# A change to a kernel

A Trainium2 kernel in Tile. Each change is traced through the code before it is run; then its result is given, and at the end why.

## The inputs

From the reference program:

~~~python
D_MODEL = 1024
BATCH = 1
SEQ = 256
DEPTH = 2
GRID_W = 64
CTX_LEN = 256
D_MIX = D_MODEL
HEAD_DIM = 64
POOL_GROUPS = 4
POOL_WINDOWS = (2, 4, 8, 16)
POOL_DIM = D_MIX // 4
POOL_GROUP_DIM = POOL_DIM // POOL_GROUPS
NA_HEADS = (D_MIX - POOL_DIM) // 2 // HEAD_DIM
NA_DIM = NA_HEADS * HEAD_DIM
NA_KH = 8
NA_KW = 16
RET_HEADS = (D_MIX - POOL_DIM - NA_DIM) // HEAD_DIM
RET_DIM = RET_HEADS * HEAD_DIM
RET_CHUNK = 128
D_FF = 2816
CONV_W = 3
ROPE_BASE = 10000.0
ROT_QUARTER = HEAD_DIM // 4
EPS = 1e-6
NEG_INF = -1e30
IN_SIZES = (POOL_DIM, NA_DIM, NA_DIM, NA_DIM, RET_DIM, RET_DIM, RET_DIM, RET_DIM)
IN_DIM = sum(IN_SIZES)
SPLIT_POINTS = tuple(int(s) for s in np.cumsum(IN_SIZES)[:-1])
GROUP_WIDTH = D_MODEL // 2
GROUP_HEADS = GROUP_WIDTH // HEAD_DIM
RW_HEADS = GROUP_HEADS
RW_DIM = GROUP_WIDTH
DECAY_LORA = 64
AAA_LORA = 64
GATE_LORA = 128
RW_GN_EPS = 64e-5
MLA_HEADS = GROUP_HEADS
MLA_NOPE = HEAD_DIM
MLA_ROPE = HEAD_DIM // 2
MLA_V = HEAD_DIM
TOP_K = 2
def setup_inputs(seed=0):
    out = dict(first_inputs(seed))
    for name, value in second_inputs(seed + 1).items():
        if name != "x":
            out[name + "_2"] = value
    return out
def setup_inputs(seed=0):
    import zlib
    import numpy as np
    out = dict(_drawn_inputs(seed))
    spreads = {}
    factors = {'na_rpb': 5.777, 'ret_gn_g': 3.933, 'mla_qnorm_0_2': 3.989, 'rw_lnx_b_0_2': 2.743}
    for name, (base, spread) in spreads.items():
        noise = np.random.default_rng([zlib.crc32(name.encode()), seed]).standard_normal(out[name].shape)
        drawn = base * np.exp(spread * noise) if base else spread * noise
        out[name] = __import__('jax').numpy.asarray(drawn.astype(out[name].dtype))
    for name, factor in factors.items():
        out[name] = (out[name] * factor).astype(out[name].dtype)
    return out
~~~

## The kernel

This version passes the check below. Parts that the changes do not touch are left out, as marked.

~~~python
from contextlib import ExitStack
import numpy as np
import concourse.bass as bass
import concourse.tile as tile
from concourse import mybir
from concourse._compat import with_exitstack
F32 = mybir.dt.float32
F32R = mybir.dt.float32r
AF = mybir.ActivationFunctionType
OP = mybir.AluOpType
AX = mybir.AxisListType
PSUM = bass.MemoryType.PSUM
P = 128
D = 1024
KT = 8
S = 256
DFF = 2816
# ... lines 18 to 23 stand in the diff
B0_AHEAD = {"removal": 30, "decays": 60}
VECS = (
    ("c", 8), ("c_ctx", 8), ("b_mod", 96), ("norm1_g", 16), ("pool_scale", 4), ("ret_gn_g", 6),
    ("norm2_g", 16), ("conv_w", 264), ("conv_b", 88), ("final_g", 8),
    ("norm_mix_0_2", 8), ("shift_mu_0_2", 14), ("rw_w0_0_2", 4), ("rw_a0_0_2", 4), ("rw_kk_0_2", 4),
    ("rw_ka_0_2", 4), ("rw_rk_0_2", 4), ("rw_lnx_g_0_2", 4), ("rw_lnx_b_0_2", 4), ("mla_qnorm_0_2", 2),
    ("mla_kvnorm_0_2", 1), ("norm_ffn_0_2", 8), ("norm_mix_1_2", 8), ("norm_ffn_1_2", 8), ("final_norm_2", 8),
)
VOFF = {}
_o = 0
for _n, _c in VECS:
    VOFF[_n] = _o
    _o += _c
NVEC = _o
def _const_parts():
# ... lines 39 to 41 left out
    out["ident"] = np.eye(P, dtype=f)
# ... lines 43 to 49 left out
    for g, w in enumerate((2, 4, 8, 16)):
# ... lines 51 to 67 left out
    pos = np.arange(S)
    ar = (pos // 64).astype(f)[None] * inv[:, None]
    ac = (pos % 64).astype(f)[None] * inv[:, None]
# ... lines 71 to 83 left out
    sel = np.zeros((P, 8), f)
    for g in range(4):
        sel[32 * g, 2 * g] = 1.0
        sel[32 * g + 2, 2 * g] = 1.0
        sel[32 * g + 1, 2 * g + 1] = 1.0
        sel[32 * g + 3, 2 * g + 1] = 1.0
    out["msel"] = sel
# ... lines 91 to 103 left out
    ang = pos.astype(f)[None] * (f(10000.0) ** (-np.arange(0, 32, 2, dtype=f) / f(32))).astype(f)[:, None]
    out["cosM"] = np.tile(np.cos(ang).astype(f), (8, 1))
    out["sinM"] = np.tile(np.sin(ang).astype(f), (8, 1))
    ang = pos.astype(f)[None] * (f(10000.0) ** (-np.arange(0, 64, 2, dtype=f) / f(64))).astype(f)[:, None]
# ... lines 108 to 118 left out
    out["iota"] = np.tile(np.arange(P, dtype=f), (P, 1))
# ... lines 120 to 125 left out
GROUPS = {
    "com": ("ident", "mean", "blk"),
# ... lines 128 to 130 left out
    "M": ("supper", "ones", "iota", "elow"),
# ... lines 132 to 134 left out
class Rwkv:
    def __init__(self, b, r, k, v, wa, gd, w2a2, g2):
        self.b, self.nc, self.mp = b, b.nc, b.mp
# ... lines 138 to 140 left out
    def X(self, tag):
        return self.b.mk(self.mp, [P, 4, P], F32, tag)
    def padded(self, dst, src, g, ts):
        for par in range(2):
            rows = slice(64 * par, 64 * par + 64)
            self.nc.gpsimd.tensor_copy(dst[rows, par::2], src[rows, 2 * g:2 * g + 2, ts])
    def mm(self, o, l, r):
        self.nc.tensor.matmul(o, l, r, start=True, stop=True)
    def each(self, fn):
        ps = self.b.smps()
# ... lines 151 to 153 left out
    def decays(self):
# ... lines 155 to 157 left out
        sg, a, cum, e0, em = [self.T4(t) for t in ("sg", "a", "cum", "e0", "em")]
        for j in range(4):
# ... lines 160 to 164 left out
            nc.vector.tensor_tensor_scan(cum[:, j], b.c("seg"), sg[:, j], 0.0, op0=OP.mult, op1=OP.add)
        c0 = float(np.exp(-0.5))
        e1 = sg
        nc.vector.tensor_tensor(flat(e1), flat(cum), flat(sg), op=OP.subtract)
        nc.scalar.activation(flat(e0), flat(cum), AF.Exp, scale=-c0)
        nc.scalar.activation(flat(em), flat(cum), AF.Exp, scale=c0)
        nc.scalar.activation(flat(e1), flat(e1), AF.Exp, scale=-c0)
        self.el = b.mk(self.mp, [P, 4, 4], F32, "el")
        nc.vector.tensor_copy(self.el, e0[:, :, 63::64])
        self.a, self.cum, self.e0, self.e1, self.em = a, cum, e0, e1, em
    def removal(self):
        nc, b = self.nc, self.b
        TT = nc.vector.tensor_tensor
        k = self.k
        kn = self.kn = self.T4("kn")
# ... lines 180 to 186 left out
    def keys(self):
        nc, b = self.nc, self.b
        TT = nc.vector.tensor_tensor
        k, a, kn = self.k, self.a, self.kn
# ... lines 191 to 197 left out
        TT(flat(bb), flat(kn), flat(a), op=OP.mult)
        TT(flat(bb), flat(bb), flat(self.em), op=OP.mult)
        TT(flat(kd), flat(kn), flat(self.e1), op=OP.mult)
        self.bb, self.kd = bb, kd
    def blocks(self):
        nc, b, mp = self.nc, self.b, self.mp
# ... lines 204 to 211 left out
        for tt in range(2):
# ... lines 213 to 228 left out
        nc, b, mp = self.nc, self.b, self.mp
        TT = nc.vector.tensor_tensor
# ... lines 231 to 249 left out
        TT = nc.vector.tensor_tensor
        r, k, v = self.r, self.k, self.v
        kb, bon = self.em, self.cum
        TT(flat(bon), flat(r), flat(k), op=OP.mult)
        TT(flat(kb), flat(k), flat(self.em), op=OP.mult)
        TT(flat(r), flat(r), flat(self.e0), op=OP.mult)
# ... lines 256 to 273 left out
    def group(self, g, yt):
        nc, b, mp = self.nc, self.b, self.mp
        TT = nc.vector.tensor_tensor
        mm, each = self.mm, self.each
# ... lines 278 to 281 left out
        X = lambda tag: self.X(tag + str(g))
# ... lines 283 to 286 left out
        for tt in range(2):
# ... lines 288 to 294 left out
                    nc.tensor.transpose(ps[:, i * P:i * P + P], src[:, 2 * g + i, ts], b.c("ident"))
# ... lines 296 to 343 left out
            for c in range(2):
                cs = slice(64 * c, 64 * c + 64)
                ch = 2 * tt + c
# ... lines 347 to 366 left out
                if ch < 3:
                    s3 = sp[:, :P].rearrange("p (j v) -> p j v", j=2)
                    if ch:
                        TT(sg_, s3, sg_, op=OP.add)
                        s3 = sg_
# ... lines 372 to 375 left out
    def finish(self, j, yt):
# ... lines 377 to 386 left out
class Build:
    def __init__(self, ctx, tc, I, taps=None, upto=None):
        self.ctx, self.tc, self.nc, self.I = ctx, tc, tc.nc, I
# ... lines 390 to 396 left out
        self.cs = {}
# ... lines 398 to 400 left out
    def mk(self, pool, shape, dt=F32, tag=None, bufs=None):
        self.n += 1
        kw = {} if bufs is None else {"bufs": bufs}
        return pool.tile(shape, dt, name=f"{tag}_{self.n}", tag=tag, **kw)
    def psum(self, bufs):
        self.px = ExitStack()
        self.psb = bufs
        self.ps = self.px.enter_context(self.tc.tile_pool(name=f"ps{bufs[0]}", bufs=1, space=PSUM, reuse_waits="tile"))
    def mmps(self):
        return self.mk(self.ps, [P, 512], F32, "mm", self.psb[0])
    def smps(self):
        return self.mk(self.ps, [P, 512], F32, "sm", self.psb[1])
    def t2k(self):
        return self.mk(self.wk, [P, 512], F32, "t2k", self.nt2k)
    def c(self, name):
        return self.cs[name]
# ... lines 417 to 426 left out
    def v(self, name, i, n=1):
        o = VOFF[name]
        return self.V[:, o + i:o + i + n]
# ... lines 430 to 435 left out
        nc.vector.tensor_tensor(dl, src, dh.bitcast(F32), op=OP.subtract)
    def load_w(self, src, kt, cols):
        units = []
        for k0, w3, kn in self.load_f(src, kt, cols):
            sub = self.sub
            nsub = -(-kn // (sub // cols))
            st = -(-kn // nsub)
            for s0 in range(0, kn, st):
                sn = min(st, kn - s0)
                wh = self.mk(self.wp, [P, sub], F32R, "wh", self.wbufs[1])
                wl = self.mk(self.wp, [P, sub], F32R, "wl", self.wbufs[1])
                r = lambda t: t[:, :sn * cols].rearrange("p (k c) -> p k c", k=sn)
                self.split(r(wh), r(wl), w3[:, s0:s0 + sn])
                units.append((k0 + s0, sn, r(wh), r(wl)))
        return units
    def load_f(self, src, kt, cols):
        step = min(kt, self.slot // cols)
        for k0 in range(0, kt, step):
            kn = min(step, kt - k0)
# ... lines 455 to 458 left out
    def mm3(self, out, lh, ll, rh, rl, first, last):
        nc = self.nc
        nc.tensor.matmul(out, lh, rh, start=first, stop=False)
        nc.tensor.matmul(out, lh, rl, start=False, stop=False)
        nc.tensor.matmul(out, ll, rh, start=False, stop=last)
    def fm(self, units, c0, act, t0, n, M=P):
        ah, al = act
        ps = self.mmps()
        ks = [(k0 + i, wh[:, i, c0:c0 + M], wl[:, i, c0:c0 + M]) for k0, kn, wh, wl in units for i in range(kn)]
        for i, (k, wh, wl) in enumerate(ks):
            self.mm3(ps[:M, :n], wh, wl, ah[:, k, t0:t0 + n], al[:, k, t0:t0 + n], i == 0, i == len(ks) - 1)
        return ps
    def side(self, ws, act, ns):
        ah, al = act
        ps = [self.mmps() for _ in ws]
        ks = [[(k0 + i, wh[:, i], wl[:, i]) for k0, kn, wh, wl in w for i in range(kn)] for w in ws]
        for i in range(len(ks[0])):
            for o, n, kw in zip(ps, ns, ks):
                k, wh, wl = kw[i]
                self.mm3(o[:, :n], wh, wl, ah[:, k, :n], al[:, k, :n], i == 0, i == len(kw) - 1)
        return ps
    def tm(self, units, c0, n, act, t0):
        ah, al = act
        ps = self.mmps()
        ks = [(k0 + i, wh[:, i, c0:c0 + n], wl[:, i, c0:c0 + n]) for k0, kn, wh, wl in units for i in range(kn)]
        for i, (k, wh, wl) in enumerate(ks):
            self.mm3(ps[:, :n], ah[:, k, t0:t0 + P], al[:, k, t0:t0 + P], wh, wl, i == 0, i == len(ks) - 1)
        return ps
    def rstd(self, src, kts, n, ones, eps, lead=None):
# ... lines 488 to 490 left out
        ps = self.smps()
# ... lines 492 to 516 left out
        ps, out = self.smps(), self.smps()
# ... lines 518 to 533 left out
            self.nc.tensor.matmul(out[:, t * P:t * P + P], cols[:, t:t + 1].to_broadcast([P, P]), self.c("ident"),
                                  start=True, stop=True)
    def first_rstd(self, h):
        nc = self.nc
        ps = self.smps()
# ... lines 539 to 543 left out
        nc.scalar.activation(r, ps, AF.Sqrt, bias=self.eps)
        nc.vector.reciprocal(r, r)
        return r
    def modnorm(self, h, act, streams, gs, sh, rs=None, first=None):
        nc = self.nc
        n = S * len(streams)
        rs = rs if rs is not None else self.rstd(h, KT, n, self.c("mean"), self.eps)
        ah, al = act
        for k in range(KT):
# ... lines 553 to 555 left out
            for i, s in enumerate(streams):
                sl = slice(i * S, i * S + S)
# ... lines 558 to 590 left out
    def mods(self, l, chunks, plain=()):
        nc = self.nc
        for g0 in range(0, len(chunks), 4):
# ... lines 594 to 596 left out
            for gi, ch in enumerate(grp):
                src = self.I["w_mod"][l, ch]
# ... lines 599 to 621 left out
        for ch in chunks:
# ... lines 623 to 643 left out
        for _ in range(n):
# ... lines 645 to 651 left out
        for _ in g:
# ... lines 653 to 697 left out
                nc.tensor.transpose(pt[:, k * P:k * P + P], pr[:, k * P:k * P + P], self.c("ident"))
# ... lines 699 to 709 left out
        nc, I = self.nc, self.I
# ... lines 711 to 745 left out
    def retention(self, l, hp, rq, rk, rv, gate, ns):
# ... lines 747 to 749 left out
        for par in range(2):
# ... lines 751 to 754 left out
            for s in range(ns):
                A = self.mk(self.wk, [P, 4, S], F32, "t4k", 3)
                vts = []
                for ks in ((0, 1) if s == 0 else (1,)):
                    ps = self.smps()
                    for kt in range(2):
                        k0 = ks * S + kt * P
# ... lines 762 to 777 left out
        ps = self.smps()
# ... lines 779 to 794 left out
    def neighborhood(self, l, hp, naq, nak, nav, out, ns):
        nc, I = self.nc, self.I
        raw = self.mk(self.wk, [P, 2, 2, 4, 64], F32, "t4k", 3)
        src = I["rpb"]
# ... lines 799 to 807 left out
        for par in range(2):
# ... lines 809 to 814 left out
            for s in range(ns):
                scs = []
                nk = 4 if s == 0 else 2
                for qt in range(2):
                    q0 = s * S + qt * P
                    ps = self.smps()
                    k0 = 0 if s == 0 else S
# ... lines 822 to 829 left out
    def layer_a(self, l):
        nc, tc, I = self.nc, self.tc, self.I
        ns = 2 if l == 0 else 1
        N = 2 * S
        NX = ns * S
# ... lines 835 to 840 left out
        rs = self.first_rstd(h) if l == 0 else self.rstd(h, KT, N, self.c("mean"), self.eps)
# ... lines 842 to 859 left out
        first = [self.load_w(wq[i], KT, P) for i in lead]
# ... lines 861 to 864 left out
        mp = mx.enter_context(tc.tile_pool(name=f"mix{l}", bufs=1, reuse_waits="tile"))
# ... lines 866 to 885 left out
        first = dict(zip(lead, self.side(first, act, [{0: NX, 6: NX, 12: NX}.get(i, N) for i in lead])))
        pairs = [qk[:2], qk[2:]]
        def pool():
            with tc.tile_pool(name=f"p{l}", bufs=1, reuse_waits="tile") as pp:
# ... lines 890 to 903 left out
        def keep(hp):
# ... lines 905 to 915 left out
            nc.scalar.activation(gate, feat(12 + hp, NX)[:, :NX], AF.Silu)
# ... lines 917 to 930 left out
        for ft in range(KT):
            w = self.load_w(I["w_out"][l, ft], KT, P)
# ... lines 933 to 936 left out
        first = [self.load_w(w_up[i], KT, P) for i in (0, NF, 1)]
        gs, sh = self.gains(l, 1, "norm2_g")
        self.modnorm(h, act, tuple(range(ns)), gs, sh)
        first = self.side(first, act, (NX,) * 3)
# ... lines 941 to 945 left out
        def up(i):
            ps = first.pop(0) if first else self.fm(self.load_w(w_up[i], KT, P), 0, act, 0, NX)
            return self.conv(l, ps, i, ns)
        for half in range(2):
            for f in range(HT):
                j = half * HT + f
                a = up(j)
                nc.scalar.activation(a[:, :NX], a[:, :NX], AF.Silu)
# ... lines 954 to 958 left out
            for ft in range(0, KT, 2):
                ws = [self.load_w(I["w_down"][l, ft + i][:, half * HT:(half + 1) * HT], HT, P) for i in range(2)]
                ps = self.side(ws, (gh, gl), (NX, NX)) if ft == 0 else (self.fm(w, 0, (gh, gl), 0, NX) for w in ws)
                for i, p in enumerate(ps):
# ... lines 963 to 965 left out
        rs = self.leave() if l else None
        ex.close()
        return rs
    def conv(self, l, ps, f, ns):
        nc = self.nc
        n = ns * S
        u = self.t2k()
        wv = lambda j: self.v("conv_w", (l * 3 + j) * 44 + f)
        nc.scalar.activation(u[:, :n], ps[:, :n], AF.Identity, bias=self.v("conv_b", l * 44 + f), scale=wv(1))
        u3 = u[:, :n].rearrange("p (s t) -> p s t", s=ns)
        p3 = ps[:, :n].rearrange("p (s t) -> p s t", s=ns)
        nc.vector.scalar_tensor_tensor(u3[:, :, 1:], p3[:, :, :S - 1], wv(0), u3[:, :, 1:], op0=OP.mult, op1=OP.add)
        nc.vector.scalar_tensor_tensor(u3[:, :, :S - 1], p3[:, :, 1:], wv(2), u3[:, :, :S - 1], op0=OP.mult, op1=OP.add)
        return u
    def residual(self, l, ft, ps, base, ns):
        for s in range(ns):
            sl = slice(s * S, s * S + S)
            self.nc.vector.scalar_tensor_tensor(self.h[:, ft, sl], ps[:, sl], self.mod[l][s][:, base + ft:base + ft + 1],
                                                self.h[:, ft, sl], op0=OP.mult, op1=OP.add)
    def weights(self, pool_ctx, name, bufs, slot=1536, sub=1536, side=None):
        self.slot, self.sub = slot, sub
        self.wp = pool_ctx.enter_context(self.tc.tile_pool(name=name, bufs=2, side=side, reuse_waits="tile"))
# ... lines 988 to 999 left out
        nc, I = self.nc, self.I
# ... lines 1001 to 1003 left out
    def block1(self):
        nc, I = self.nc, self.I
# ... lines 1006 to 1014 left out
        src = I["decays"]
        nc.gpsimd.dma_start(out=self.lg, in_=bass.AP(tensor=src.tensor, offset=src.offset, ap=[[0, P], [1, 24]]))
# ... lines 1017 to 1019 left out
        nc.vector.tensor_scalar(self.lgb, self.lg, float(S), None, op0=OP.mult)
        self.mods_setup()
        rs = self.layer_a(0)
        if self.upto != "a0":
            rs, enter = self.layer_a(1)
            return rs, enter, bx
        bx.close()
    def leave(self):
        nc = self.nc
        ps = self.smps()
        r = self.mk(self.wk, [P, 8], F32, "rs", 1)
        total = self.mk(self.wk, [P, 2 * S], F32, "ssq", 1)
        h = self.h
        for k in range(KT):
            sq = self.t2k()
            hk = self.h[:, k, :S]
            nc.scalar.activation(sq[:, :S], hk, AF.Square)
            nc.scalar.activation(sq[:, S:], hk, AF.Square, scale=self.v("final_g", k))
# ... lines 1038 to 1041 left out
            elif k < KT - 2:
                nc.gpsimd.tensor_tensor(total, total, sq, op=OP.add)
# ... lines 1044 to 1047 left out
        r1, r2 = r[:, :2], r[:, 2:4]
        nc.scalar.activation(r1, ps[:, :2], AF.Sqrt, bias=self.eps)
        nc.vector.reciprocal(r1, r1)
        out = self.smps()
        self.spread(out, r1)
        nc.vector.tensor_tensor(r2, r1, r1, op=OP.mult)
        nc.vector.tensor_tensor(r2, r2, ps[:, 2:4], op=OP.mult)
        nc.scalar.activation(r2, r2, AF.Sqrt, bias=self.eps)
        nc.vector.reciprocal(r2, r2)
        self.spread(out[:, S:], r2)
        def enter(k):
            nc.vector.scalar_tensor_tensor(self.hb[:, k], h[:, k, :S], self.v("final_g", k), out[:, :S],
                                           op0=OP.mult, op1=OP.mult)
        return out[:, S:], enter
# ... lines 1062 to 1068 stand in the diff
        nc = self.nc
        ps = self.smps()
        nc.tensor.matmul(ps[:, :P], q[:, :P], k[:, :P], start=True, stop=True)
        nc.tensor.matmul(ps[:, P:P + S], q[:, P:], k, start=True, stop=True)
        yield
        sc = self.t2k()
        nc.vector.scalar_tensor_tensor(sc[:, :3 * P], ps[:, :3 * P], scale, self.c("causal"), op0=OP.mult, op1=OP.add)
        PT = self.t2k()
        pr = self.t2k()
        for qt, (c0, c1) in enumerate(((0, P), (P, 3 * P))):
            nm = self.mk(self.wk, [P, 1], F32, "nm", 4)
            nc.vector.tensor_reduce(nm, sc[:, c0:c1], axis=AX.X, op=OP.max, negate=True)
            sm = self.mk(self.wk, [P, 1], F32, "sum", 4)
            nc.scalar.activation(pr[:, c0:c1], sc[:, c0:c1], AF.Exp, bias=nm, accum_out=sm)
            nc.vector.reciprocal(sm, sm)
            nc.vector.tensor_scalar(pr[:, c0:c1], pr[:, c0:c1], sm, None, op0=OP.mult)
        yield
        pt = self.smps()
        for c in range(0, 3 * P, P):
            nc.tensor.transpose(pt[:, c:c + P], pr[:, c:c + P], self.c("ident"))
        nc.scalar.copy(PT[:, :3 * P], pt[:, :3 * P])
        yield
        o = ops[opart:opart + 64]
        nc.tensor.matmul(o, v(0), PT[:, :S], start=True, stop=False, skip_group_check=True)
        nc.tensor.matmul(o[:, P:], v(1), PT[:, S:S + P], start=False, stop=True, skip_group_check=True)
    def layer_b0(self, rs=None, enter=None, leave=None):
        nc, tc, I = self.nc, self.tc, self.I
# ... lines 1096 to 1101 left out
        mkact = lambda: (self.mk(ap_, [P, KT, S], F32R, "ah"), self.mk(ap_, [P, KT, S], F32R, "al"))
        mx = ExitStack()
        act = mkact()
        first = [self.load_w(I["w_in_0_2"][i], KT, P) for i in B0_ORDER[:3]]
        self.modnorm(h, act, (0,), {0: self.v("norm_mix_0_2", 0, KT)}, None, rs, enter)
# ... lines 1107 to 1109 left out
        first = self.side(first, act, (S,) * 3)
        mp = self.mp = mx.enter_context(tc.tile_pool(name="mixb0", bufs=1, reuse_waits="tile"))
# ... lines 1112 to 1122 left out
        nc.vector.tensor_scalar(omu, self.v("shift_mu_0_2", 0, 14), -1.0, 1.0, op0=OP.mult, op1=OP.add)
# ... lines 1124 to 1131 left out
        for i in range(2):
            src = I["mla_wuq_0_2"][i * P:i * P + P].rearrange("p (h c) -> p h c", h=8)
            nc.gpsimd.dma_start(out=wqn[:, i], in_=src[:, :, :64])
            nc.gpsimd.dma_start(out=wqr[:, i], in_=src[:, :, 64:])
        wkv = self.mk(mp, [P, 8, P], F32, "wukv")
        nc.gpsimd.dma_start(out=wkv.rearrange("p h c -> p (h c)"), in_=I["mla_wukv_0_2"])
        def shifted(ps, ft, dst):
            nc.scalar.activation(dst, ps, AF.Copy, scale=omu[:, ft:ft + 1])
            nc.vector.scalar_tensor_tensor(dst[:, 1:], ps[:, :S - 1], self.v("shift_mu_0_2", ft), dst[:, 1:],
                                           op0=OP.mult, op1=OP.add)
        w_in = I["w_in_0_2"]
        def proj(*fts):
            for ft in fts:
                m = P if ft < 17 else 32
                if first:
                    ps = first.pop(0)[:, :S]
                else:
                    w = self.load_w(w_in[ft] if ft < 17 else I["w_kpe"], KT, m)
# ... lines 1150 to 1154 left out
                elif ft < 16:
                    nc.scalar.copy(ql[:, ft - 14], ps)
                elif ft == 16:
                    nc.scalar.copy(kvl[:, 0], ps)
                else:
                    nc.scalar.copy(kraw[:m], ps)
# ... lines 1161 to 1167 left out
        t1 = self.t2k()
        ps = self.mmps()
# ... lines 1170 to 1173 left out
        nc.vector.tensor_tensor(kpe, t1[:, :S], t1[:, S:], op=OP.add)
# ... lines 1175 to 1185 left out
        rs = self.rstd(h, KT, S, self.c("mean"), self.eps)
        ex.close()
        return rs
# ... lines 1189 to 1204 left out
    def out_proj(self, w_out, yt, k0):
        yt = [t[:, k0:k0 + 4] for t in yt]
        for c in range(0, KT, 2):
            w = self.load_w(w_out[c // 2][:, k0:k0 + 4], 4, 2 * P)
            for ft in (c, c + 1):
                ps = self.fm(w, (ft - c) * P, yt, 0, S)
                self.nc.vector.tensor_tensor(self.h[:, ft, :S], ps[:, :S], self.h[:, ft, :S], op=OP.add)
                yield
    def ffn_b(self, act):
        nc, tc, I = self.nc, self.tc, self.I
# ... lines 1215 to 1219 left out
        first = [self.load_w(w, KT, P) for w in (wg[0], wu[0], wg[1])]
        self.modnorm(self.h, act, (0,), {0: self.v("norm_ffn_0_2", 0, KT)}, None)
        first = self.side(first, act, (S,) * 3)
# ... lines 1223 to 1235 left out
    def rope(self, ps, swap, cos, sin, writes, scale=1.0):
# ... lines 1237 to 1243 left out
        for dst, rows in writes:
            nc.vector.tensor_tensor(dst, t1[rows, :S], t1[rows, S:], op=OP.add)
    def mla(self, wqn, wqr, wkv, ql, kvl, kpe, yt):
        nc, mp, I = self.nc, self.mp, self.I
        vv = self.mk(mp, [P, 2, 8, 64], F32, "w2a2")
        def norm(x, kts, mult, name):
# ... lines 1250 to 1259 left out
            rs = self.mmps()
# ... lines 1261 to 1265 left out
        for tt in range(2):
# ... lines 1267 to 1307 left out
    def layer_b1(self, rs):
        nc, tc, I = self.nc, self.tc, self.I
# ... lines 1310 to 1316 left out
        first = [self.load_w(wq[i], KT, P) for i in (0, 4, 1)]
        self.modnorm(h, act, (0,), {0: self.v("norm_mix_1_2", 0, KT)}, None, rs)
        first = self.side(first, act, (S,) * 3)
        mp = ex.enter_context(tc.tile_pool(name="mixb1", bufs=1, reuse_waits="tile"))
# ... lines 1321 to 1337 left out
        ps = self.fm(w, 0, act, 0, S, M=8)
        mn = self.mk(xp, [8, S], F32, "mn")
        ab = self.mk(xp, [8, S], F32, "ab")
        on = self.mk(xp, [8, S], F32, "on")
# ... lines 1342 to 1344 left out
        nc.scalar.activation(ab, ab, AF.Exp, scale=-1.0)
        nc.scalar.activation(ab, ab, AF.Ln, bias=1.0)
        nc.vector.tensor_tensor(mn, mn, ab, op=OP.subtract)
        dc = self.mk(xp, [8, S], F32, "dc")
        nd = self.mk(xp, [8, S], F32, "nd")
        nc.vector.tensor_tensor_scan(dc, on, mn, 0.0, op0=OP.mult, op1=OP.add)
# ... lines 1351 to 1359 left out
        yt = (self.mk(ap_, [P, KT, S], F32R, "yh"), self.mk(ap_, [P, KT, S], F32R, "yl"))
        live = []
# ... lines 1362 to 1365 left out
        def feat(i):
            ps = first.pop(0) if first else self.fm(self.load_w(wq[i], KT, P), 0, act, 0, S)
            step()
            return ps[:, :S]
        def tok(i, dst):
            w = self.load_w(I["w_v_1_2"][i], KT, 512)
            for tt in range(2):
                nc.scalar.copy(dst[:, tt], self.tm(w, 0, 512, act, tt * P))
                step()
                step()
        def pair(kt, q, k, v, scale):
            ops = self.smps()
            heads = [self.attention(q(par), k(par), lambda i, c=64 * (2 * (kt % 4) + par): v[:, i, c:c + 64], 64 * par,
                                    ops[:, :S], scale) for par in range(2)]
# ... lines 1380 to 1385 left out
        for hp in range(4):
            ps = feat(hp)
            for par in range(2):
                nc.scalar.activation(fq[half(par), 2 * hp + par], ps[half(par)], AF.Copy, scale=0.125)
            ps = feat(4 + hp)
            for par in range(2):
                nc.scalar.copy(fk[half(par), 2 * hp + par], ps[half(par)])
            if hp == 1:
                tok(0, fv)
            if hp:
                for i in ((0, 1) if hp == 1 else (hp,)):
                    live.append(pair(i, lambda par, i=i: fq[:, 2 * i + par], lambda par, i=i: fk[:, 2 * i + par], fv, 1.0))
        tok(1, mv)
        for hp in range(4):
# ... lines 1400 to 1402 left out
            self.rope(ps, "swap32", "cosF", "sinF", [(mkk[:, hp], slice(0, P))])
            live.append(pair(4 + hp, lambda par, hp=hp: mq[:, 2 * hp + par], lambda par, hp=hp: mkk[:, hp], mv, 0.125))
        live.append(self.out_proj(I["w_out_1_2"], yt, 0))
# ... lines 1406 to 1409 left out
        tg = self.mk(ap_, [P, KT, S], F32, "ah")
        sums = [self.smps() for _ in range(4)]
        total = self.mk(ap_, [P, S], F32, "al")
        def routing(k):
            sq = self.t2k()
            nc.scalar.activation(sq[:, :S], h[:, k, :S], AF.Square)
            nc.vector.tensor_scalar(tg[:, k], h[:, k, :S], self.v("norm_ffn_1_2", k), None, op0=OP.mult)
            for tt in range(2):
                sl = slice(tt * P, tt * P + P)
                nc.tensor.matmul(sums[2 + tt][:, :8], tg[:, k, sl], rw[:, k], start=k == 0, stop=k == KT - 1)
            if k < KT - 2:
                if k == KT - 3:
                    nc.scalar.activation(root, sq[:, :1], AF.Sqrt)
                if k:
                    nc.gpsimd.tensor_tensor(total, total, sq[:, :S], op=OP.add)
# ... lines 1425 to 1427 left out
            for src in (total, sq) if k == KT - 2 else (sq,):
                for tt in range(2):
                    nc.tensor.matmul(sums[tt][:, :1], src[:, tt * P:tt * P + P], self.c("mean")[:, :1],
                                     start=src is total, stop=k == KT - 1)
        for ft, _ in enumerate(self.out_proj(I["w_out_1_2"], yt, 4)):
# ... lines 1433 to 1436 left out
        for tt in range(2):
            for hf in range(2):
                ps = self.mmps()
                for k in range(4):
                    nc.tensor.transpose(ps[:, k * P:k * P + P], tg[:, 4 * hf + k, tt * P:tt * P + P], self.c("ident"))
                copies.append((tt, slice(512 * hf, 512 * hf + 512), ps))
        ex.close()
        return sums, copies
    def moe(self, sums, copies):
        nc, tc, I = self.nc, self.tc, self.I
        TT = nc.vector.tensor_tensor
# ... lines 1448 to 1450 left out
        mp = ex.enter_context(tc.tile_pool(name="moe", bufs=1, reuse_waits="tile"))
        self.nt2k = 3
        self.t2k()
        self.extra = (ex.enter_context(tc.tile_pool(name="wx", bufs=1, side="right", reuse_waits="tile")), 6)
        self.nload = self.wbufs[0]
        E = 8
        FE = 3584
        NC = FE // 512
        rx = ExitStack()
        rp = rx.enter_context(tc.tile_pool(name="rt", bufs=1, reuse_waits="tile"))
        th = self.mk(mp, [P, 2, D], F32R, "th")
        tl = self.mk(mp, [P, 2, D], F32R, "tl")
        sel = self.mk(mp, [P, 2, E], F32, "sel")
        pos = self.mk(mp, [P, 2, E], F32, "pos")
        comb = self.mk(mp, [P, 2, E, 2], F32R, "comb")
        idr = self.mk(mp, [P, P], F32R, "idr")
        nc.vector.tensor_copy(idr, self.c("ident"))
        rs = self.mk(rp, [P, 2], F32, "rst")
        lg = self.mk(rp, [P, 2, E], F32, "lgt")
        for tt in range(2):
            nc.scalar.activation(rs[:, tt:tt + 1], sums[tt][:, :1], AF.Sqrt, bias=self.eps)
        lr = self.mk(rp, [P, 2, E], F32, "lgr")
        for tt in range(2):
            nc.vector.tensor_copy(lr[:, tt], sums[2 + tt][:, :E])
        nc.vector.reciprocal(rs, rs)
        for tt, sl, ps in copies:
            nc.scalar.activation(th[:, tt, sl], ps, AF.Copy, scale=rs[:, tt:tt + 1])
        view = lambda t: t[:, :2 * E * E].rearrange("p (t a b) -> p t a b", t=2, a=E)
        gt, eq = view(self.t2k()), view(self.t2k())
        rk = self.mk(rp, [P, 2, E], F32, "rnk")
        a = lr[:, :, None, :].to_broadcast([P, 2, E, E])
        b = lr[:, :, :, None].to_broadcast([P, 2, E, E])
        TT(eq, a, b, op=OP.is_equal)
        TT(eq, eq, self.c("elow").rearrange("p (a b) -> p a b", a=E)[:, None].to_broadcast([P, 2, E, E]), op=OP.mult)
        TT(gt, a, b, op=OP.is_gt)
        TT(gt, gt, eq, op=OP.add)
        nc.vector.tensor_reduce(rk, gt, axis=AX.X, op=OP.add)
        nc.vector.tensor_scalar(sel, rk, 1.5, None, op0=OP.is_lt)
        ps = self.smps()
        nc.tensor.matmul(ps[:, :2 * E], self.c("supper"), sel, start=True, stop=False)
        nc.tensor.matmul(ps[:, E:2 * E], self.c("ones"), sel[:, 0], start=False, stop=True)
        cps = self.smps()
# ... lines 1493 to 1502 stand in the diff
        for tt, sl, pt in copies:
            nc.vector.scalar_tensor_tensor(tl[:, tt, sl], pt, rs[:, tt:tt + 1], th[:, tt, sl].bitcast(F32),
                                           op0=OP.mult, op1=OP.subtract)
        cnt = self.mk(mp, [P, 1], F32, "cnt")
        cnti = self.mk(mp, [P, 1], mybir.dt.int32, "cnti")
# ... lines 1508 to 1514 stand in the diff
                nm = self.mk(rp, [P, 1], F32, "rnm")
                nc.vector.tensor_reduce(nm, lg[:, tt], axis=AX.X, op=OP.max, negate=True)
                ex_ = self.mk(rp, [P, E], F32, "rex")
                sm = self.mk(rp, [P, 1], F32, "rsm")
                nc.scalar.activation(ex_, lg[:, tt], AF.Exp, bias=nm)
                TT(ex_, ex_, sel[:, tt], op=OP.mult)
                nc.vector.tensor_reduce(sm, ex_, axis=AX.X, op=OP.add)
                nc.vector.reciprocal(sm, sm)
                nc.vector.tensor_scalar(ex_, ex_, sm, None, op0=OP.mult)
# ... lines 1524 to 1540 stand in the diff
        gates()
        rx.close()
        nx = None
        prev = None
# ... lines 1545 to 1552 stand in the diff
                    if prev[1] == NC - 1:
                        self.combine(mp, prev[0], dn, G, comb, idr)
                prev = (e, ch, a)
            if e % 2:
# ... lines 1557 to 1585 stand in the diff
            dn = [self.mk(self.ps, [P, 512], F32, "dn", 2) for _ in range(2)]
        ah, al = a
        for k0, kn, wh, wl in self.load_w(self.I["moe_wd_1_2"][e, ch], 4, D):
            for i in range(kn):
# ... lines 1590 to 1636 stand in the diff
                G = self.mk(mp, [P, 2, P], F32, "eah", 2)
# ... lines 1638 to 1644 stand in the diff
                    for src in (th, tl):
                        for tt in range(2):
                            nc.tensor.matmul(ps[:, :P], src[:, tt, k * P:k * P + P].bitcast(F32), G[:, tt],
                                             start=i == 0, stop=i == 3)
                            i += 1
                    nc.scalar.copy(xg[:, k], ps[:, :P])
                dn = [self.mk(self.ps, [P, 512], F32, "dn", 2) for _ in range(2)]
                def wload(src, kn, cols):
                    t = self.mk(self.wp, [P, self.slot], F32, "wf", self.wbufs[0])
                    t3 = t[:, :kn * cols].rearrange("p (k c) -> p k c", k=kn)
                    nc.sync.dma_start(out=t3, in_=src)
                    return t3
# ... lines 1657 to 1663 stand in the diff
                                nc.tensor.matmul(ps, xg[:, k0 + i], w[:, i], start=k0 + i == 0, stop=k0 + i == KT - 1)
                        pg.append(ps)
                    s = self.t2k()
                    nc.scalar.activation(s, pg[0], AF.Silu)
                    TT(s, s, pg[1], op=OP.mult)
                    ps = self.smps()
                    for j in range(4):
                        nc.tensor.transpose(ps[:, j * P:j * P + P], s[:, j * P:j * P + P], self.c("ident"))
                    at = self.t2k()
                    nc.scalar.copy(at, ps)
                    for k0 in range(0, 4, 2):
                        w = wload(I["moe_wd_1_2"][bass.ds(e, 1), ch, :, k0:k0 + 2, :].rearrange("o p k c -> p (o k) c"), 2, D)
                        for i in range(2):
                            k = k0 + i
                            for hf in range(2):
                                nc.tensor.matmul(dn[hf], at[:, k * P:k * P + P], w[:, i, 512 * hf:512 * hf + 512],
                                                 start=ch == 0 and k == 0, stop=ch == 6 and k == 3)
                gt = self.mk(mp, [P, S], F32, "GT")
                ps = self.smps()
                for tt in range(2):
                    nc.tensor.matmul(ps[:, tt * P:tt * P + P], G[:, tt], self.c("ident"), start=True, stop=True)
                nc.scalar.copy(gt, ps[:, :S])
                ps = self.smps()
                for tt in range(2):
                    nc.tensor.matmul(ps[:, :1], G[:, tt], r[:, tt, 2:3], start=tt == 0, stop=tt == 1)
                cse = self.mk(self.wk, [P, 1], F32, "cse", 2)
                nc.scalar.copy(cse, ps[:, :1])
                y = self.mk(mp, [P, D], F32, "yh")
                for hf in range(2):
                    nc.scalar.activation(y[:, 512 * hf:512 * hf + 512], dn[hf], AF.Copy, scale=cse)
                for k in range(KT):
                    ps = self.smps()
                    nc.tensor.matmul(ps[:, :S], y[:, k * P:k * P + P], gt, start=True, stop=True)
                    TT(self.h[:, k], self.h[:, k], ps[:, :S], op=OP.add)
            finish()
    def block2(self, *entry):
        self.dp = self.ctx.enter_context(self.tc.tile_pool(name="dp", bufs=1, space=bass.MemoryType.DRAM))
        rs = self.layer_b0(*entry)
# ... lines 1702 to 1705 left out
        routed = self.layer_b1(rs)
# ... lines 1707 to 1726 left out
def host(inputs):
# ... lines 1728 to 1744 left out
    for n in ("moe_wg_1_2", "moe_wu_1_2"):
# ... lines 1746 to 1748 left out
    a["vecs"] = np.ascontiguousarray(np.concatenate([np.reshape(inputs[n], (-1, P)) for n, _ in VECS], 0).T)
# ... lines 1750 to 1762 left out
def kernel(**inputs):
# ... lines 1764 to 1767 left out
    I = {n: nc.dram_tensor(n, a.shape, mybir.dt.from_np(a.dtype), kind="ExternalInput").ap() for n, a in arrays.items()}
    I["out"] = nc.dram_tensor("out_0_dram", (D, S), F32, kind="ExternalOutput").ap()
# ... lines 1770 to 1773 left out
~~~

## The check

Each version is built for the chip and then run in the instruction-level simulator with its race detector on. The run must end, and the outputs must be finite and agree with the reference within bounds. A version can fail by a data race, a semaphore race, a deadlock, NaN or inf, wrong values, a read of memory that it has not written, or a refusal by the build. The simulator fills memory that was never written with NaN and refuses most reads of bytes that still belong to an earlier tile. Tile gives a tile its slot at its first write; tiles of one tag take their slots in the order in which the code first writes them, while other ready work may be reordered; a deadlock over slots is found when the kernel is built.

## Change 1, to the kernel above

~~~diff
--- before.py
+++ after.py
@@ -18,6 +18,7 @@
 NF = DFF // P
 NEG = -1e30
 MLA_STEPS = 1.4
+SLOTS = 96
 MODS_F32 = (1,3,5)
 B0_ORDER = (3, 4, 5, 6, 7, 12, "removal", 0, "decays", 13, 2, 8, 17, "keys", 10, 11, "blocks", 1, 9, 14, "inverses", 15, 16, "queries")
 A_ORDER = (("r0", "p", "n0", "r1", "n1", "n2", "r2"), ("n0", "n1", "r0", "r1", "n2", "r2", "p"))
@@ -1062,7 +1063,7 @@
     def norm_into(self, dst, name, then=lambda k: None):
         rs = self.rstd(self.h, KT, S, self.c("mean"), self.eps, 0)
         for k in range(KT):
-            self.nc.vector.scalar_tensor_tensor(dst[:, k, :S], self.h[:, k, :S], self.v(name, k), rs[:, :S],
+            self.nc.vector.scalar_tensor_tensor(dst[k // 4][:, k % 4, :S], self.h[:, k, :S], self.v(name, k), rs[:, :S],
                                                 op0=OP.mult, op1=OP.mult)
             then(k)
     def attention(self, q, k, v, opart, ops, scale):
@@ -1493,10 +1494,10 @@
         for tt in range(2):
             nc.tensor.matmul(cps[:, :E], self.c("ones"), sel[:, tt], start=tt == 0, stop=tt == 1)
         nc.vector.tensor_copy(pos, ps[:, :2 * E].rearrange("p (t e) -> p t e", t=2))
-        G = self.mk(mp, [P, 2, E, P], F32R, "G")
+        G = self.mk(mp, [P, 2, E, SLOTS], F32R, "G")
         def dispatch(e):
             for tt in range(2):
-                nc.vector.tensor_scalar(G[:, tt, e], self.c("iota"), pos[:, tt, e:e + 1], sel[:, tt, e:e + 1],
+                nc.vector.tensor_scalar(G[:, tt, e], self.c("iota")[:, :SLOTS], pos[:, tt, e:e + 1], sel[:, tt, e:e + 1],
                                         op0=OP.is_equal, op1=OP.mult)
         dispatch(0)
         dispatch(1)
@@ -1508,7 +1509,7 @@
         nc.vector.tensor_reduce(cnt, cps[:, :E], axis=AX.X, op=OP.max)
         nc.vector.tensor_copy(cnti, cnt)
         self.px.close()
-        self.psum((4, 2))
+        self.psum((2, 2))
         def gates():
             for tt in range(2):
                 nc.vector.tensor_scalar(lg[:, tt], lr[:, tt], rs[:, tt:tt + 1], None, op0=OP.mult)
@@ -1524,17 +1525,18 @@
                 nc.scalar.copy(comb[:, tt, :, 0], ex_)
                 TT(comb[:, tt, :, 1], ex_, comb[:, tt, :, 0].bitcast(F32), op=OP.subtract)
         def gather(e0):
-            xh = self.mk(mp, [P, KT, S], F32R, "xh")
-            xl = self.mk(mp, [P, KT, S], F32R, "xl")
+            xs = [self.mk(mp, [P, KT, 2 * SLOTS], F32R, "xg", 3) for _ in range(2)]
+            n = 2 * SLOTS
             for k in range(KT):
                 ps = self.smps()
                 for m, src in enumerate((th, tl)):
                     for tt in range(2):
-                        nc.tensor.matmul(ps[:, m * S:m * S + S], src[:, tt, k * P:k * P + P], G[:, tt, e0:e0 + 2],
+                        nc.tensor.matmul(ps[:, m * n:m * n + n], src[:, tt, k * P:k * P + P], G[:, tt, e0:e0 + 2],
                                          start=tt == 0, stop=tt == 1)
-                nc.scalar.copy(xh[:, k], ps[:, :S])
-                nc.vector.tensor_copy(xl[:, k], ps[:, S:])
-            return xh, xl
+                v = ps[:, :2 * n].rearrange("p (m e c) -> p e m c", m=2, e=2)
+                for i, (x, copy) in enumerate(zip(xs, (nc.scalar.copy, nc.vector.tensor_copy))):
+                    copy(x[:, k].rearrange("p (m c) -> p m c", m=2), v[:, i])
+            return xs
         x = gather(0)
         for e in range(2, E):
             dispatch(e)
@@ -1545,8 +1547,8 @@
         dn = None
         for e in range(E):
             for ch in range(NC):
-                a = self.gate_up(mp, e, ch, x, (e % 2) * P)
-                if e % 2 and ch == NC - 1 and e + 1 < E:
+                a = self.gate_up(mp, e, ch, x[e % 2])
+                if e % 2 and ch == 3 and e + 1 < E:
                     nx = gather(e + 1)
                 if prev is not None:
                     dn = self.down(dn, *prev, NC)
@@ -1557,29 +1559,46 @@
                 x = nx
         dn = self.down(dn, *prev, NC)
         self.combine(mp, prev[0], dn, G, comb, idr)
-        of = self.mk(mp, [P, KT, S], F32, "xh")
         out = I["out"].rearrange("(k p) t -> p k t", p=P)
         def finish():
-            self.norm_into(of, "final_norm_2", lambda k: k % 2 and nc.sync.dma_start(out=out[:, k - 1:k + 1], in_=of[:, k - 1:k + 1]))
+            of = [self.mk(mp, [P, 4, S], F32, t) for t in ("yh", "yl")]
+            self.norm_into(of, "final_norm_2", lambda k: k % 2 and nc.sync.dma_start(out=out[:, k - 1:k + 1], in_=of[k // 4][:, k % 4 - 1:k % 4 + 1]))
         finish()
         self.overflow(mp, cnti, pos, sel, comb, th, tl, finish)
         ex.close()
         self.px.close()
-    def gate_up(self, mp, e, ch, x, c0):
+    def gate_up(self, mp, e, ch, x):
         nc, I = self.nc, self.I
         TT = nc.vector.tensor_tensor
-        pg = [self.tm(self.load_w(I[n][e, ch], KT, 512), 0, 512, x, c0) for n in ("moe_wg_1_2", "moe_wu_1_2")]
-        s = self.t2k()
-        nc.scalar.activation(s, pg[0], AF.Silu)
-        TT(s, s, pg[1], op=OP.mult)
-        ps = self.smps()
-        for j in range(4):
-            nc.tensor.transpose(ps[:, j * P:j * P + P], s[:, j * P:j * P + P], self.c("ident"))
-        ah = self.mk(mp, [P, 4, P], F32R, "eah", 2)
-        al = self.mk(mp, [P, 4, P], F32R, "eal", 2)
-        p3 = ps.rearrange("p (j t) -> p j t", j=4)
-        nc.scalar.copy(ah, p3)
-        TT(al, p3, ah.bitcast(F32), op=OP.subtract)
+        n = 2 * SLOTS
+        sums = []
+        for name in ("moe_wg_1_2", "moe_wu_1_2"):
+            pg = self.mk(self.ps, [P, 2, 512], F32, "mm", 2)
+            for k0, kn, wh, wl in self.load_w(I[name][e, ch], KT, 512):
+                for i in range(kn):
+                    k = k0 + i
+                    for j in range(4):
+                        o = pg[:, j // 2, j % 2 * n:j % 2 * n + n]
+                        f = slice(j * P, j * P + P)
+                        nc.tensor.matmul(o, wh[:, i, f], x[:, k], start=k == 0 and j % 2 == 0, stop=False,
+                                         skip_group_check=True)
+                        nc.tensor.matmul(o[:, :SLOTS], wl[:, i, f], x[:, k, :SLOTS], start=False, stop=k == KT - 1,
+                                         skip_group_check=True)
+            v = pg[:, :, :2 * n].rearrange("p b (j h c) -> p b j h c", j=2, h=2)
+            t = self.t2k()[:, :4 * SLOTS]
+            t4 = t.rearrange("p (b j c) -> p b j c", b=2, j=2)
+            nc.scalar.copy(t4, v[:, :, :, 1])
+            TT(t4, v[:, :, :, 0], t4, op=OP.add)
+            if not sums:
+                nc.scalar.activation(t, t, AF.Silu)
+            sums.append(t)
+        s = sums[0]
+        TT(s, s, sums[1], op=OP.mult)
+        ah = self.mk(mp, [P, 4, SLOTS], F32R, "eah", 2)
+        al = self.mk(mp, [P, 4, SLOTS], F32R, "eal", 2)
+        s3 = s.rearrange("p (j t) -> p j t", j=4)
+        nc.scalar.copy(ah, s3)
+        TT(al, s3, ah.bitcast(F32), op=OP.subtract)
         return ah, al
     def down(self, dn, e, ch, a, NC):
         if ch == 0:
@@ -1590,47 +1609,52 @@
                 k = k0 + i
                 for hf in range(2):
                     sl = slice(512 * hf, 512 * hf + 512)
-                    self.mm3(dn[hf], ah[:, k], al[:, k], wh[:, i, sl], wl[:, i, sl],
+                    self.mm3(dn[hf][:SLOTS], ah[:, k], al[:, k], wh[:, i, sl], wl[:, i, sl],
                              ch == 0 and k == 0, ch == NC - 1 and k == 3)
         return dn
     def combine(self, mp, e, dn, G, comb, idr):
         nc = self.nc
         TT = nc.vector.tensor_tensor
+        C = SLOTS
         gt = self.mk(mp, [P, S], F32R, "GT")
         ps = self.smps()
         for tt in range(2):
-            nc.tensor.matmul(ps[:, tt * P:tt * P + P], G[:, tt, e], idr, start=True, stop=True)
-        nc.scalar.copy(gt, ps[:, :S])
+            nc.tensor.matmul(ps[:C, tt * P:tt * P + P], G[:, tt, e], idr, start=True, stop=True)
+        nc.scalar.copy(gt[:C], ps[:C, :S])
         ps = self.smps()
         for tt in range(2):
-            nc.tensor.matmul(ps[:, :2], G[:, tt, e], comb[:, tt, e], start=tt == 0, stop=tt == 1)
+            nc.tensor.matmul(ps[:C, :2], G[:, tt, e], comb[:, tt, e], start=tt == 0, stop=tt == 1)
         cs = self.mk(self.wk, [P, 1], F32, "cse", 2)
-        nc.vector.tensor_reduce(cs, ps[:, :2], axis=AX.X, op=OP.add)
+        nc.vector.tensor_reduce(cs[:C], ps[:C, :2], axis=AX.X, op=OP.add)
         yh = self.mk(mp, [P, D], F32R, "yh")
         yl = self.mk(mp, [P, D], F32R, "yl")
         for hf in range(2):
             sl = slice(512 * hf, 512 * hf + 512)
-            nc.scalar.activation(yh[:, sl], dn[hf], AF.Copy, scale=cs)
-            nc.vector.scalar_tensor_tensor(yl[:, sl], dn[hf], cs, yh[:, sl].bitcast(F32), op0=OP.mult, op1=OP.subtract)
+            nc.scalar.activation(yh[:C, sl], dn[hf][:C], AF.Copy, scale=cs[:C])
+            nc.vector.scalar_tensor_tensor(yl[:C, sl], dn[hf][:C], cs[:C], yh[:C, sl].bitcast(F32),
+                                           op0=OP.mult, op1=OP.subtract)
         for k in range(0, KT, 2):
             ps = self.smps()
             for i in range(2):
                 f = slice((k + i) * P, (k + i) * P + P)
-                nc.tensor.matmul(ps[:, i * S:i * S + S], yh[:, f], gt, start=True, stop=False)
-                nc.tensor.matmul(ps[:, i * S:i * S + S], yl[:, f], gt, start=False, stop=True)
+                nc.tensor.matmul(ps[:, i * S:i * S + S], yh[:C, f], gt[:C], start=True, stop=False)
+                nc.tensor.matmul(ps[:, i * S:i * S + S], yl[:C, f], gt[:C], start=False, stop=True)
             hv = self.h[:, k:k + 2].rearrange("p a b -> p (a b)")
             TT(hv, hv, ps, op=OP.add)
     def overflow(self, mp, cnti, pos, sel, comb, th, tl, finish):
+        n = self.nc.values_load(cnti[0:1, 0:1], min_val=0, max_val=S)
+        for first in range(SLOTS, S, P):
+            self.overflow_part(mp, n, first, pos, sel, comb, th, tl, finish)
+    def overflow_part(self, mp, n, first, pos, sel, comb, th, tl, finish):
         nc, tc, I = self.nc, self.tc, self.I
         TT = nc.vector.tensor_tensor
-        rec = self.mk(self.dp, [P, 2, 8, 3], F32, "rec")
+        rec = self.mk(self.dp, [P, 2, 8, 3], F32, f"rec{first}")
         rs = self.mk(mp, [P, 2, 8, 3], F32, "recs")
-        nc.vector.tensor_scalar(rs[:, :, :, 0], pos, float(-P), None, op0=OP.add)
+        nc.vector.tensor_scalar(rs[:, :, :, 0], pos, float(-first), None, op0=OP.add)
         nc.vector.tensor_copy(rs[:, :, :, 1], sel)
         TT(rs[:, :, :, 2], comb[:, :, :, 0].bitcast(F32), comb[:, :, :, 1].bitcast(F32), op=OP.add)
         nc.sync.dma_start(out=rec, in_=rs)
-        n = nc.values_load(cnti[0:1, 0:1], min_val=0, max_val=S)
-        with tc.If(n > P):
+        with tc.If(n > first):
             with tc.For_i(0, 8, 1) as e:
                 r = self.mk(mp, [P, 2, 3], F32, "ovr")
                 nc.sync.dma_start(out=r, in_=rec[:, :, bass.ds(e, 1), :].rearrange("p t o c -> p t (o c)"))
@@ -1638,7 +1662,7 @@
                 for tt in range(2):
                     nc.vector.tensor_scalar(G[:, tt], self.c("iota"), r[:, tt, 0:1], r[:, tt, 1:2],
                                             op0=OP.is_equal, op1=OP.mult)
-                xg = self.mk(mp, [P, KT, P], F32, "xl")
+                xg = self.mk(mp, [P, KT, P], F32, "xg", 3)
                 for k in range(KT):
                     ps = self.smps()
                     i = 0
@@ -1657,7 +1681,7 @@
                 for ch in range(7):
                     pg = []
                     for name in ("moe_wg_1_2", "moe_wu_1_2"):
-                        ps = self.mmps()
+                        ps = self.mk(self.ps, [P, 2, 512], F32, "mm", 2)[:, 0]
                         for k0 in range(0, KT, 4):
                             w = wload(I[name][bass.ds(e, 1), ch, :, k0:k0 + 4, :].rearrange("o p k c -> p (o k) c"), 4, 512)
                             for i in range(4):
~~~

### Trace

**1. The diff in order.**
- `SLOTS = 96` is new; it replaces 128 as the number of token slots per expert.
- `norm_into` indexes `dst[k // 4][:, k % 4, :S]`.
- `G` becomes [P, 2, 8, 96] and `dispatch` compares against `iota[:, :96]`.
- The last PSUM pool becomes `psum((2, 2))`.
- `gather` makes two "xg" tiles (3 slots), one per expert, each holding a hi half and a lo half.
- The expert loop passes `x[e % 2]` and gathers at `ch == 3`.
- `finish` puts its output in "yh" and "yl".
- `gate_up` swaps operands: weights are stationary, "mm" tiles are [P, 2, 512], and the transposes go.
- `down` and `combine` use 96 partitions.
- `overflow` loops over `first` = 96 and 224, with DRAM tags `rec96` and `rec224`.

**2. Gather.** n = 192. For m = 0, tt = 0 and 1 write columns 0:192; for m = 1 they write 192:384, within 512. The m = 1 `start` clears the whole bank's written bits, but the m = 0 sum is already complete and its data stays. `"p (m e c) -> p e m c"` with m = e = 2 gives c = 96; `v[:, i]` is [P, 2, 96], and `x[:, k]` viewed as `(m c)` is [P, 2, 96]. So xs[0] holds expert e0 as hi 0:96 and lo 96:192. ScalarE and VectorE read one bank here; Tile serializes two engines on one bank.

**3. The three "xg" slots.** Gather(0) takes slots 0 and 1. At e = 1, ch = 3, gather(2) takes slot 2, and then slot 0, whose tile (expert 0) had its last read at e = 0, ch = 6. Expert 1, in slot 1, is still needed for ch 4 to 6 and is untouched. At e = 3 the live tile is expert 3 in slot 0; gather(4) takes slots 1 and 2, held by the finished experts 1 and 2. At e = 5 the same pattern holds, and e = 7 gathers nothing. `x = nx` runs only after the odd expert's channel loop. No slot cycle forms.

**4. PSUM room.** "mm" is 2 tiles of 4096 B, so 4 banks; "sm" is 2 and "dn" is 2. That makes 8 banks exactly, 16 KiB per partition. The old pool's last readers, the `tl` loop and the count reduction, stand before `self.px.close()`.

**5. Does gate_up accumulate correctly with one `start` per bank?** At k = 0:
- j = 0 writes bank 0, columns 0:192, with start. Its `wl` matmul adds to 0:96.
- j = 1 writes 192:384 without start. Its bits were just cleared by j = 0, so it overwrites and sets them. Its `wl` then adds to 192:288.
- j = 2 starts bank 1 and j = 3 follows in the same way.

At k = 1 to 7 all add. The Trainium skill's PSUM page gives this as one of the two working idioms: start only on the first matmul in the bank, with disjoint columns. No second start lands in a bank while its sums are open. Could j = 1 overtake j = 0 at k = 0? Both read the same `wh` unit and x, become ready together, and touch one bank of one tile. Tile keeps queue order for TensorE pairs in a bank, and matmuls complete in program order.

**6. The unstopped lo half.** `o[:, 96:192]` never receives `stop`. `skip_group_check=True` is set, and the stop flag has no effect on the data. `attention` also leaves columns whose own matmul had `stop=False`, and they are read later.

**7. The evacuation.** `v` is [P, 2, 2, 2, 96] and `v[:, :, :, 1]` is [P, 2, 2, 96], three free dims with steps 512, 192 and 1. `TT` takes three 3-D patterns, and the router's [P, 2, E, E] operations use as many. Only one input of `TT` is in PSUM. ScalarE copies wh·xl, then VectorE adds wh·xh + wl·xh: the same three products as `mm3`. `t` is [P, 384], fully written, in order (b, j, c), so block 2b + j is at (2b + j)·96. That matches `s.rearrange("p (j t)", j=4)` and leaves features on partitions, as `down` wants, so no transpose is missing.

**8. t2k and "eah".** Two t2k tiles per call over three slots: call 2's second tile needs a slot freed by one of call 1's, whose last readers are the multiply `TT(s, s, sums[1])` for the second tile, and the copy to `ah` and the subtraction for `al` for the first. All precede it and wait on nothing later. "eah" and "eal" keep two slots each.

**9. Rows beyond 96: is any read unwritten?** `dn[hf][:SLOTS]` is written with M = 96. In `combine`, `gt[:C]`, `cs[:C]`, `yh[:C]` and `yl[:C]` are written, and every later read carries `:C`, including both final matmuls, which contract over 96 partitions from 0. No read reaches rows 96 to 127.

**10. Tokens past slot 96.** A token with pos ≥ 96 matches no `iota[:, :96]` entry, so `G` is zero for it. The part with first = 96 covers 96 to 223 and the part with first = 224 covers 224 to 351, which is enough for at most 256 tokens. No token is counted twice, and `n > first` guards each part. `n` is loaded once from `cnti`, written long before. "recs" has one slot, so its second fill waits for the first DMA.

**11. The overflow body's tags.** "xg" there needs 4096 B of 6144. "mm" is made with the same shape and sliced `[:, 0]`, one bank. `G` needs 1024 B in "eah" (1536 B). `finish` reuses "yh" after `y`; Tile orders that by release.

**12. finish.** `of` tiles are 4 × 256 × 4 = 4096 B, the size of `yh` and `yl`. k = 1, 3 send of[0] 0:2 and 2:4; k = 5, 7 send of[1] likewise, after both columns are written. Other callers of `norm_into`, if any, are in left-out lines.

**13. SBUF.** G −2048 B, "xg" against xh and xl +2048 B, "eah"/"eal" −2048 B. The pool shrinks.

**14. Weighing.** No fault was found. The riskiest new access is j = 1 and j = 3 writing without start; the line `start=k == 0 and j % 2 == 0` closes it by clearing the bank first. What remains is builder behaviour on two-bank tiles, 96-row operands and a register reused in two `If` blocks. The forecast is a pass.

Verdict before the run: it passes the check (chance of passing: 86 in 100).

### Result

The version passed the check. It also gave the right result on a Trainium2 chip.

## Why change 1 passed

A near version deadlocked:

~~~text
DeadlockException: Deadlock detected!
Tile yh_5448_30549 (needed by I-30135, BassTileLoopBlock from kernel.py::1658) is waiting for a slot of tag 'yh' of pool 'moe' (bufs=1); all of that tag's slots are held by yh_5339_30060.
If the tiles on a line above must be live at the same time, raise bufs= for their tag or give some of them another tag.
  line 1794, in kernel: with tile.TileContext(nc) as tc:
~~~

From that version to this one:

~~~diff
--- before.py
+++ after.py
@@ -1560,7 +1560,7 @@
         dn = self.down(dn, *prev, NC)
         self.combine(mp, prev[0], dn, G, comb, idr)
-        of = [self.mk(mp, [P, 4, S], F32, t) for t in ("yh", "yl")]
         out = I["out"].rearrange("(k p) t -> p k t", p=P)
         def finish():
+            of = [self.mk(mp, [P, 4, S], F32, t) for t in ("yh", "yl")]
             self.norm_into(of, "final_norm_2", lambda k: k % 2 and nc.sync.dma_start(out=out[:, k - 1:k + 1], in_=of[k // 4][:, k % 4 - 1:k % 4 + 1]))
         finish()
~~~

The easiest place to break is tag "yh" of the one-buffer pool "moe". Three kinds of tile share it: `yh` in `combine`, the output tile in `finish`, and `y = self.mk(mp, [P, D], F32, "yh")` inside the overflow loop. `finish()` runs once after the last `combine` and again in each overflow part, after the loop that writes `y`.

Here `of = [self.mk(mp, [P, 4, S], F32, t) for t in ("yh", "yl")]` stands inside `finish`, so each call has its own tiles. The first call's tile ends with its output DMAs, `y` can take the slot, and the next call's tile follows `y`.

In the near version that line stood above `def finish()`. One tile was written before the overflow and again after the loop, so it stayed live across it. The loop's `y` needed the slot, while the tile's last use came after the loop. The message fits: a tile needed by a `BassTileLoopBlock` waits for "yh" with `bufs=1`, held by yh_5339_30060, likely `of`; yh_5448_30549 is likely `y`. The deciding rule, one slot per buffer held until the last use, comes from the message and the tile rules. The build stopped there, so nothing of the near version reached a chip.

The trace in hindsight. The forecast was right. Recounted: 4 + 2 + 2 banks; slots of 6144 B for "xg"; `range(96, 256, 128)` gives 96 and 224; SBUF −2048 + 2048 − 2048 B.

Step 11 comes closest to the deciding place: "`finish` reuses "yh" after `y`; Tile orders that by release." That holds only because `of` is made inside `finish`; the step did not quote that line or count the calls, and it rests on Tile's general behaviour. Step 14 put the main risk at the shared-bank `start`, which is sound but is not where the near version broke.

The result settles step 14's doubts about two-bank tiles, 96-row operands and the register used in two `If` blocks. Step 12 left other `norm_into` callers open in unprinted lines.

To carry over. When a helper called both before and after a loop gets its tiles from a one-buffer tag that the loop also writes, check whether each call makes its own tile or one tile stays live across the loop.
